# A change to a kernel

A Trainium2 kernel in raw Bass. Each change is traced through the code before it is run; then its result is given, and at the end why.

## The inputs

From the reference program:

~~~python
D_MODEL = 1024
BATCH = 1
SEQ = 1024
DEPTH = 1
DEC_BATCH = 8
DEC_SEQ = 8
PAST_LEN = 8192
PAGE_SIZE = 128
CONV_DIM = D_MODEL // 2
CONV_W = 3
GLA_HEADS = 4
GLA_DK = D_MODEL // 2
GLA_DV = D_MODEL
GLA_HEAD_K = GLA_DK // GLA_HEADS
GLA_HEAD_V = GLA_DV // GLA_HEADS
GLA_GATE_RANK = 16
GLA_GATE_TAU = 16.0
GLA_CHUNK = 16
PEER_HEADS = 8
PEER_NKEYS = 128
PEER_EXPERTS = PEER_NKEYS * PEER_NKEYS
PEER_QDIM = 256
PEER_HALF = PEER_QDIM // 2
PEER_TOPK = 16
PEER_BLOCK = 128
N_MOD = 6
EPS = 1e-6
IN_SIZES = (CONV_DIM, CONV_DIM, CONV_DIM, GLA_DK, GLA_DK, GLA_DV, GLA_DV, D_MODEL, D_MODEL, GLA_GATE_RANK)
W_IN_COLS = sum(IN_SIZES)
kernel_name = "hybrid_conv_gla_peer_decoder_step"
_drawn_inputs = setup_inputs
def setup_inputs(seed: int = 0) -> dict:
    key = jax.random.key(seed)
    ks = jax.random.split(key, 26)
    def nrm(k, shape, scale):
        return jax.random.normal(k, shape, jnp.float32) * scale
    def gain(k, width):
        return 1.0 + nrm(k, (DEPTH, width), 0.05)
    return {
        'x_prompt': nrm(ks[0], (BATCH, SEQ, D_MODEL), 1.0),
        'x_sample': nrm(ks[1], (DEC_BATCH, DEC_SEQ, D_MODEL), 1.0),
        'c_prompt': nrm(ks[2], (BATCH, D_MODEL), 1.0),
        'c_sample': nrm(ks[3], (DEC_BATCH, D_MODEL), 1.0),
        'state_conv': nrm(ks[4], (DEPTH, DEC_BATCH, CONV_W - 1, CONV_DIM), 1.0),
        'state_gla': nrm(ks[5], (DEPTH, DEC_BATCH, GLA_HEADS, GLA_HEAD_K, GLA_HEAD_V), 1.0),
        'norm_mix_pre': gain(ks[6], D_MODEL),
        'norm_mix_post': gain(ks[7], D_MODEL),
        'norm_ffn_pre': gain(ks[8], D_MODEL),
        'norm_ffn_post': gain(ks[9], D_MODEL),
        'w_ada': nrm(ks[10], (DEPTH, D_MODEL, N_MOD * D_MODEL), 0.5 * D_MODEL ** -0.5),
        'b_ada': nrm(ks[11], (DEPTH, N_MOD * D_MODEL), 0.02),
        'w_in': nrm(ks[12], (DEPTH, D_MODEL, W_IN_COLS), D_MODEL ** -0.5),
        'conv_w': nrm(ks[13], (DEPTH, CONV_W, CONV_DIM), CONV_W ** -0.5),
        'conv_b': nrm(ks[14], (DEPTH, CONV_DIM), 0.02),
        'w_alpha': nrm(ks[15], (DEPTH, GLA_GATE_RANK, GLA_DK), GLA_GATE_RANK ** -0.5),
        'b_alpha': nrm(ks[16], (DEPTH, GLA_DK), 0.1),
        'gla_norm_w': gain(ks[17], GLA_DV),
        'w_proj_a': nrm(ks[18], (DEPTH, CONV_DIM, D_MODEL), CONV_DIM ** -0.5),
        'w_proj_b': nrm(ks[19], (DEPTH, GLA_DV, D_MODEL), GLA_DV ** -0.5),
        'w_out': nrm(ks[20], (DEPTH, D_MODEL, D_MODEL), D_MODEL ** -0.5),
        'peer_wq': nrm(ks[21], (DEPTH, D_MODEL, PEER_HEADS * PEER_QDIM), D_MODEL ** -0.5),
        'peer_subkeys': nrm(ks[22], (DEPTH, PEER_HEADS, 2, PEER_NKEYS, PEER_HALF), PEER_HALF ** -0.5),
        'peer_u': nrm(ks[23], (DEPTH, PEER_EXPERTS, D_MODEL), D_MODEL ** -0.5),
        'peer_v': nrm(ks[24], (DEPTH, PEER_EXPERTS, D_MODEL), PEER_HEADS ** -0.5),
    }
def setup_inputs(seed=0):
    import zlib
    import numpy as np
    out = dict(_drawn_inputs(seed))
    spreads = {}
    factors = {'norm_ffn_post': 3.907, 'conv_b': 2.772}
    for name, (base, spread) in spreads.items():
        noise = np.random.default_rng([zlib.crc32(name.encode()), seed]).standard_normal(out[name].shape)
        drawn = base * np.exp(spread * noise) if base else spread * noise
        out[name] = __import__('jax').numpy.asarray(drawn.astype(out[name].dtype))
    for name, factor in factors.items():
        out[name] = (out[name] * factor).astype(out[name].dtype)
    return out
~~~

## The kernel

This version passes the check below. Parts that the changes do not touch are left out, as marked.

~~~python
import numpy as np
import concourse.bass as bass
from concourse import mybir
from concourse.alu_op_type import AluOpType as ALU
from contextlib import ExitStack
F32 = mybir.dt.float32
F32R = mybir.dt.float32r
BF16 = mybir.dt.bfloat16
U32 = mybir.dt.uint32
ACT = mybir.ActivationFunctionType
AX = mybir.AxisListType
P = 128
D = 1024
KD = D // P
SEQ = 1024
NSEQ, LSEQ = 8, 8
T = SEQ + NSEQ * LSEQ
NC = 1 + NSEQ
NT = -(-T // P)
TAIL = T - (NT - 1) * P
NST = NT - 1 + NSEQ
TB = [(0, 384), (384, 384), (768, 320)]
CC = D // 2 // P
CW = 3
H, DK, DV = 4, 128, 256
RANK = 16
TAU = 16.0
LV = 7
# ... lines 29 to 38 left out
class Steps:
    def __init__(self, eng, sem, base=0):
        self.eng, self.sem, self.base, self.n = eng, sem, base, 0
    def __call__(self, ins, passed=None):
# ... lines 43 to 45 left out
        if passed is not None:
            self.eng.sem_inc(passed, 1)
# ... lines 48 to 57 left out
    for kind, (n, size) in enumerate([(P, P), (TAIL, LSEQ)]):
# ... lines 59 to 91 left out
def project3(nc, banks, w_hi, w_lo, rhs_hi, rhs_lo, nk):
    for bank, (t0, n) in zip(banks, TB):
        for k in range(nk):
            hi, lo = rhs_hi[:, k, t0:t0 + n], rhs_lo[:, k, t0:t0 + n]
            nc.tensor.matmul(bank[:, 0:n], w_hi[:, k, :], hi, start=(k == 0), stop=False)
            nc.tensor.matmul(bank[:, 0:n], w_hi[:, k, :], lo, start=False, stop=False)
            last = nc.tensor.matmul(bank[:, 0:n], w_lo[:, k, :], hi, start=False, stop=(k == nk - 1))
        yield last
def split(nc, pool, hi, lo, raw, high, low, count):
    nc.gpsimd.tensor_copy(hi, raw).then_inc(high, 1)
    pool.wait_ge(high, count)
    nc.gpsimd.tensor_tensor(lo, raw, hi.bitcast(F32), ALU.subtract).then_inc(low, 1)
# ... lines 104 to 113 left out
        for bank, (t0, n) in zip(banks, TB):
# ... lines 115 to 117 left out
def norm_roots(nc, act, s, banks, root, eps, width=D, base=0):
    for bank, (t0, n) in zip(banks, TB):
        nc.scalar.activation(root[:, t0:t0 + n], bank[:, 0:n], ACT.Ln, bias=eps[:, 0:1],
                             scale=1.0 / width).then_inc(s["logged"], 1)
    act.wait_ge(s["logged"], base + len(TB))
    nc.scalar.activation(root[:, :], root[:, :], ACT.Exp, scale=-0.5).then_inc(s["rooted"], 1)
def norm_sems(sc, tag=""):
    return {n: sc.sem(tag + n) for n in ("squared", "summed", "logged", "rooted")}
def modulate(nc, step, out, src, rstd, tmp, gain, shift, done, chunks=range(KD)):
    for k in chunks:
# ... lines 128 to 136 left out
        nc.vector.tensor_tensor(otail, tail, per_sequence(shift[:, k, 1:NC]), ALU.add).then_inc(done, 1)
def condition_phase(nc, A, G):
    with Scope(nc, "cond") as sc:
# ... lines 140 to 142 left out
        h_hi, h_lo = G["h_hi"], G["h_lo"]
# ... lines 144 to 156 left out
        row_mm, row_out, kept = (sc.sem(n) for n in "row_mm row_out kept".split())
        small_in, w_in = sc.sem("small_in"), [sc.sem(f"w_in{b}") for b in range(NBUF)]
        sig, silu, w_used, r_out, t_mm, mod_out, own, ready, done, high, low, rows_ready = (sc.sem(n) for n in (
            "sig silu w_used r_out t_mm mod_out own ready done high low rows_ready").split())
        ns = norm_sems(sc)
        PS = G["PS"]
# ... lines 163 to 185 left out
        def _(pool):
# ... lines 187 to 189 left out
            nc.gpsimd.memset(G["ident"][:, :], 0.0).then_inc(ready, 1)
            pool.wait_ge(ready, 4)
            nc.gpsimd.affine_select(out=G["ident"][:, :], in_=G["ident"][:, :], compare_op=ALU.not_equal,
                                    fill=1.0, base=0, pattern=[[-1, P]], channel_multiplier=1).then_inc(ready, 1)
# ... lines 194 to 199 left out
        def _(act):
            def raise_chunk(k):
                act.wait_ge(done, k + 1)
                nc.scalar.activation(h_hi[:, k, :], x[:, k, :], ACT.Copy).then_inc(high, 1)
            act.wait_ge(small_in, 48)
            nc.scalar.activation(sc_c[:], c[:], ACT.Sigmoid).then_inc(sig, 1)
            for n in range(NL):
                act.wait_ge(w_used, n + 1)
                if n >= 2:
                    act.wait_ge(t_mm, n - 1)
                nc.scalar.activation(rows_mod[:, n % 2, :], PS[0:NC, n % 2, 0:WN], ACT.Copy).then_inc(r_out, 1)
# ... lines 211 to 220 left out
            for q in range(NROW):
                act.wait_ge(row_mm, q + 1)
                first = 2 * (q % 2)
                nc.scalar.activation(lines[:, q, :], PS[0:NC, first:first + 2, :].rearrange("c b d -> c (b d)"),
                                     ACT.Copy).then_inc(row_out, 1)
        @block.tensor
        def _(pe):
            pe.wait_ge(ready, 6)
            pe.wait_ge(silu, 1)
            def transposes(n):
                pe.wait_ge(r_out, n + 1)
# ... lines 232 to 236 left out
                last.then_inc(t_mm, 1)
            for n in range(NL):
                pe.wait_ge(w_in[n % NBUF], 16 * (n // NBUF) + 16)
                if n >= 2:
                    pe.wait_ge(r_out, n - 1)
# ... lines 242 to 256 left out
                    last = nc.tensor.transpose(PS[0:NC, first + k // 4, k % 4 * P:(k % 4 + 1) * P], src[:, k, :], G["ident"][:, :])
                last.then_inc(row_mm, 1)
        @block.vector
        def _(dve):
            step = Steps(dve, own)
            dve.wait_ge(sig, 1)
            nc.vector.tensor_tensor(sc_c[:], sc_c[:], c[:], ALU.mult).then_inc(silu, 1)
# ... lines 264 to 274 left out
            for n in range(NL):
                if n >= FIRST:
                    modulate(nc, step, x, x, root, tmp, gain[:, 0], shift[:, 0], done, chunks=(n - FIRST,))
                dve.wait_ge(t_mm, n + 1)
                nc.vector.tensor_tensor(mod[:, n * NF:(n + 1) * NF, :],
                                        PS[:, 2 + n % 2, 0:NF * NC].rearrange("p (b c) -> p b c", c=NC),
                                        bias[:, n * NF:(n + 1) * NF][:, :, None].broadcast_to([P, NF, NC]),
                                        ALU.add).then_inc(mod_out, 1)
                if n == FIRST - 1:
# ... lines 284 to 286 left out
                    dve.wait_ge(ns["rooted"], 1)
            dve.wait_ge(mod_out, NL)
            dve.wait_ge(t_mm, NL)
# ... lines 290 to 293 left out
            dve.sem_inc(rows_ready, 1)
def heads_phase(nc, A, G):
    with Scope(nc, "gla") as sc:
        NW = 6
        NSLOT = 4
        SLOT = (0, 1, 2, 3, 0, 1)
        h_hi, h_lo, PS = G["h_hi"], G["h_lo"], G["PS"]
        w = sc.sb("w", [P, 2, KD, P])
        w_hi, w_lo = sc.sb("w_hi", [P, NSLOT, KD, P], F32R), sc.sb("w_lo", [P, NSLOT, KD, P], F32R)
# ... lines 303 to 307 left out
        v = sc.sb("v", [P, NT, DV])
        g_hi, g_lo = sc.sb("g_hi", [P, NT, DK], F32R), sc.sb("g_lo", [P, NT, DK], F32R)
        soft = sc.sb("soft", [P, NT, DK])
# ... lines 311 to 313 left out
        E = sc.sb("E", [P, 2, LV + 2, P])
        Qc = sc.sb("Qc", [P, 3, P])
        decayed = sc.sb("decayed", [P, 4])
        least = r[:].rearrange("p e t -> p (e t)")[:, 0:NT * DK].rearrange("p (t d) -> p t d", d=DK)
        sT = sc.sb("sT", [P, P])
        kT = sc.sb("kT", [P, P])
        seq_rows = sc.sb("seq_rows", [TAIL, NSEQ])
        S = sc.sb("S", [P, DV])
        Ss = sc.sb("Ss", [P, NSEQ, DV])
        odd = Ss[:].rearrange("p s e -> p (s e)").rearrange("p (n l i) -> p n l i", n=2, i=P)
        Q2 = (sc.sb("Q", [P, LV, P]), odd[:, 0, 0:LV])
        K2 = (sc.sb("K", [P, LV + 1, P]), odd[:, 1, 0:LV + 1])
        sums, pairs = sc.sb("sums", [P, LV + 2, P], F32R), sc.sb("pairs", [P, LV + 1, P])
        sums_s, pairs_s = sc.sb("sums_s", [TAIL, LV + 2, TAIL], F32R), sc.sb("pairs_s", [TAIL, LV + 1, TAIL])
        SUMS, PAIRS = (sums, sums_s), (pairs, pairs_s)
        prod = soft[:, 0:LV + 1, :]
        kTs = E[0:TAIL, 1, 0:NSEQ, :]
        sg = v[:].rearrange("p t e -> p (t e)")[:, 0:2 * T].rearrange("p (e t) -> p e t", e=2)
        flat = soft[:].rearrange("p t d -> p (t d)")[:, 0:T]
# ... lines 333 to 345 stand in the diff
            sp.sem_inc(M["o_free"], 1)
            sp.dma_start(w_low, A["w_low"]).then_inc(M["low_in"], 16)
            def bring(i, b):
                sp.dma_start(w[:, b % 2], A["w_heads"][i, b]).then_inc(w_in[b % 2], 16)
            for b in range(2):
                bring(0, b)
# ... lines 352 to 356 left out
            for b in range(2, NW):
                sp.wait_ge(M["low_part"], b - 1)
                bring(0, b)
# ... lines 360 to 362 left out
            def put(i):
                sp.wait_ge(M["st_out"], NST * (i + 1))
                sp.dma_start(A["out_gla_p"][i], S[:]).then_inc(M["st_saved"], 16)
                sp.dma_start(A["out_gla_s"][i], Ss[:]).then_inc(M["st_saved"], 16)
                sp.wait_ge(M["st_saved"], 32 * (i + 1))
                sp.sem_inc(M["st_free"], 1)
                sp.wait_ge(M["normed"], 2 * (i + 1))
# ... lines 370 to 379 stand in the diff
                    bring(i, b)
                sp.wait_ge(M["ob_saved"], 16 * len(PARTS) * i)
                sp.sem_inc(M["o_free"], 1)
            states(H - 1)
# ... lines 384 to 386 left out
        def _(pool):
            pool.wait_ge(M["low_in"], 16)
            split(nc, pool, lw_hi[:], lw_lo[:], w_low[:], M["lw_high"], M["lw_low"], 1)
            with pool.Fori(0, H) as i:
                for b in range(NW):
                    pool.wait_ge(w_in[b % 2], 16 * (NW // 2 * i + b // 2) + 16)
                    if b < 2:
                        pool.wait_ge(M["r_mm"], 6 * i + 3 * b + 3)
# ... lines 395 to 398 left out
                    pool.sem_inc(M["passed"], 1)
                    split(nc, pool, w_hi[:, SLOT[b]], w_lo[:, SLOT[b]], w[:, b % 2], M["high"], M["low_part"], NW * i + b + 1)
        @block.tensor
        def _(pe):
            pe.sem_inc(M["r_mm"], 6)
            pe.sem_inc(M["v_mm"], NT)
# ... lines 405 to 413 left out
            with pe.Fori(0, H) as i:
                pe.wait_ge(M["low_part"], NW * i + 1)
                for last in project3(nc, [bank(0), bank(1), bank(2)], w_hi[:, 0], w_lo[:, 0], h_hi, h_lo, KD):
                    last.then_inc(M["q_mm"], 1)
                pe.wait_ge(M["low_part"], NW * i + 2)
                pe.wait_ge(M["rooted"], i + 1)
                for last in project3(nc, [bank(3), bank(4), bank(5)], w_hi[:, 1], w_lo[:, 1], h_hi, h_lo, KD):
                    last.then_inc(M["k_mm"], 1)
                pe.wait_ge(M["q_out"], 3 * i + 3)
                for t, n, _ in tiles:
                    last = nc.tensor.matmul(PS[:, t // 4, t % 4 * DK:(t % 4 + 1) * DK],
                                            low[:, col(t):col(t) + P], w_alpha[:, bass.ds(i * DK, DK)],
                                            start=True, stop=True)
                last.then_inc(M["z_mm"], 1)
                pe.wait_ge(M["low_part"], NW * i + 4)
                pe.wait_ge(M["k_out"], 3 * i + 3)
                for t, n, _ in tiles:
                    if t >= 3:
                        pe.wait_ge(M["v_out"], NT * i + t - 2)
                    out = PS[0:n, 3 + t % 3, 0:DV]
                    for kk in range(KD):
                        hi, lo = h_hi[:, kk, col(t):col(t) + n], h_lo[:, kk, col(t):col(t) + n]
                        nc.tensor.matmul(out, hi, w_hi[:, 2:4, kk, :], start=(kk == 0), stop=False)
                        nc.tensor.matmul(out, hi, w_lo[:, 2:4, kk, :], start=False, stop=False)
# ... lines 438 to 452 stand in the diff
                    for b in range(3):
                        out = PS[:, b, 0:384].rearrange("p (l i) -> p l i", l=3)[:, :, 0:n]
                        mask = SUMS[kind][0:n, 3 * b:3 * b + 3, 0:n]
                        nc.tensor.matmul(out, g_hi[0:n, t, :], mask, start=True, stop=False)
                        last = nc.tensor.matmul(out, g_lo[0:n, t, :], mask, start=False, stop=True)
                    last.then_inc(M["e_mm"], 1)
                def results(t, n, kind):
                    if t >= 1:
                        pe.wait_ge(M["st_out"], NST * i + t)
                        pe.wait_ge(M["o_out"], NT * i + t)
                    for e in range(2) if t >= 1 else ():
                        nc.tensor.matmul(PS[:, 6, e * P:e * P + n], S[:, e * P:(e + 1) * P], Qc[:, t % 3, 0:n],
                                         start=(e == 0), stop=False, skip_group_check=True)
                    pe.wait_ge(M["s_red"], NT * i + t + 1)
                    for e in range(2):
                        last = nc.tensor.matmul(PS[:, 6, e * P:e * P + n], v[0:n, t, e * P:(e + 1) * P],
                                                sT[0:n, 0:n], start=(t == 0 and e == 0), stop=True,
# ... lines 470 to 485 stand in the diff
                        lhs = K[:, l, 0:n] if l < LV else k[:, col(t):col(t) + n]
                        rhs = Q[:, l, 0:n] if l < LV else q[:, col(t):col(t) + n]
                        last = nc.tensor.matmul(PS[0:n, 3 + l // 4, l % 4 * P:l % 4 * P + n], lhs, rhs,
                                                start=True, stop=True)
                    last.then_inc(M["s_mm"], 1)
                    if t >= 1:
# ... lines 492 to 497 stand in the diff
                pe.wait_ge(M["st_in"], 16 * i + 16)
                for e in range(2):
                    last = nc.tensor.matmul(PS[:, 6, e * P:e * P + n], v[0:n, t, e * P:(e + 1) * P],
                                            sT[0:n, 0:n], start=True, stop=False)
                    for s in range(NSEQ):
                        last = nc.tensor.matmul(PS[:, 6, e * P + s * LSEQ:e * P + (s + 1) * LSEQ],
                                                Ss[:, s, e * P:(e + 1) * P],
# ... lines 505 to 517 stand in the diff
                        last = nc.tensor.matmul(PS[:, 3 + b, 0:n], G["ones"][:, :], src[:, t0:t0 + n],
                                                start=(e == 0), stop=(e == 1))
                last.then_inc(M["sums"], 1)
        @block.scalar
        def _(act):
            act.sem_inc(M["rooted"], 1)
            act.wait_ge(M["small_in"], 112)
            nc.scalar.activation(sums[:], E[:, 0], ACT.Copy).then_inc(M["masks_set"], 1)
            nc.scalar.activation(sums_s[:], E[0:TAIL, 1, :, 0:TAIL], ACT.Copy).then_inc(M["masks_set"], 1)
            act.wait_ge(M["masks_set"], 2)
            with act.Fori(0, H) as i:
                for b, (t0, n) in enumerate(TB):
                    act.wait_ge(M["q_mm"], 3 * i + 1 + b)
                    nc.scalar.activation(q[:, t0:t0 + n], PS[:, b, 0:n], ACT.Copy,
                                         scale=float(DK) ** -0.5).then_inc(M["q_out"], 1)
                steps = Steps(act, M["act_own"], 4 * i)
                act.wait_ge(M["z_min"], 2 * i + 2)
                full = PS[:, 0:2, :].rearrange("p b (t d) -> p (b t) d", d=DK)
                nc.scalar.activation(soft[:, 0:NT - 1, :], full, ACT.Abs).then_inc(M["z_abs"], 1)
                nc.scalar.activation(soft[0:TAIL, NT - 1, :], PS[0:TAIL, 2, 0:DK], ACT.Abs).then_inc(M["z_abs"], 1)
# ... lines 538 to 542 left out
                for t, n, _ in tiles:
                    act.wait_ge(M["v_mm"], NT * i + t + 1 + NT)
                    nc.scalar.activation(v[0:n, t, :], PS[0:n, 3 + t % 3, 0:DV], ACT.Copy).then_inc(M["v_out"], 1)
                    if t == 3:
                        act.wait_ge(M["g_ready"], 4 * i + 2)
# ... lines 548 to 557 stand in the diff
                        act.wait_ge(M["qk"], 3 * (NT * i + t - 2) + 3)
                    src = PS[:, 0:3, 0:384].rearrange("p b (l i) -> p b l i", l=3)[:, :, :, 0:n]
                    dst = E[:, t % 2].rearrange("p (b l) i -> p b l i", l=3)[:, :, :, 0:n]
                    nc.scalar.activation(dst, src, ACT.Exp).then_inc(M["e_exp"], 1)
                def output(t, n, kind):
                    act.wait_ge(M["o_mm"], NT * i + t + 1)
                    if t == 0:
                        act.wait_ge(M["o_free"], i + 1)
                    nc.scalar.activation(o[:, :, col(t):col(t) + n],
                                         PS[:, 6, 0:2 * P].rearrange("p (e i) -> p e i", e=2)[:, :, 0:n],
# ... lines 568 to 582 stand in the diff
                act.wait_ge(M["sums"], i + 1)
                norm_roots(nc, act, {"logged": M["logged"], "rooted": M["rooted"]}, [bank(3), bank(4), bank(5)], flat,
                           G["eps"], DV, 3 * i)
                act.wait_ge(M["st_mm"], NST * (i + 1))
                nc.scalar.activation(sg, r[:], ACT.Sigmoid).then_inc(M["r_sig"], 1)
        @block.vector
        def _(dve):
# ... lines 590 to 593 left out
            for b, (t0, n) in enumerate(TB):
                last = nc.vector.tensor_copy(low[0:RANK, t0:t0 + n], PS[0:RANK, b, 0:n])
            last.then_inc(M["low_ready"], 1)
            OWN = 4
            with dve.Fori(0, H) as i:
                step = Steps(dve, M["own"], OWN * i + 1)
                for b, (t0, n) in enumerate(TB):
                    dve.wait_ge(M["k_mm"], 3 * i + 1 + b)
                    nc.vector.tensor_copy(k[:, t0:t0 + n], PS[:, 3 + b, 0:n]).then_inc(M["k_out"], 1)
                dve.wait_ge(M["z_mm"], i + 1)
                full = PS[:, 0:2, :].rearrange("p b (t d) -> p (b t) d", d=DK)
                nc.vector.tensor_scalar(least[:, 0:NT - 1, :], full, 0.0, 1.0 / TAU, ALU.min, ALU.mult).then_inc(M["z_min"], 1)
                nc.vector.tensor_scalar(least[0:TAIL, NT - 1, :], PS[0:TAIL, 2, 0:DK], 0.0, 1.0 / TAU,
                                        ALU.min, ALU.mult).then_inc(M["z_min"], 1)
# ... lines 608 to 611 left out
                for gg, low_z, _, _ in parts:
                    nc.vector.scalar_tensor_tensor(out=gg, in0=gg, scalar=-1.0 / TAU, in1=low_z, op0=ALU.mult,
                                                   op1=ALU.add).then_inc(M["g_ready"], 1)
                dve.wait_ge(M["g_high"], 2 * i + 2)
# ... lines 616 to 618 left out
                def decay(t, n, kind):
                    tok, Et, Q, K = slice(col(t), col(t) + n), E[:, t % 2], Q2[t % 2], K2[t % 2]
                    dve.wait_ge(M["e_exp"], NT * i + t + 1)
                    if t >= 4:
                        dve.wait_ge(M["st_out"], NST * i + t - 3)
                    if t < NT - 1:
                        nc.vector.tensor_copy(decayed[:, t % 4:t % 4 + 1], Et[:, LV, n - 1:n])
                    nc.vector.tensor_tensor(Q[:, :, 0:n], Et[:, 0:LV, 0:n],
                                            q[:, None, tok].broadcast_to([P, LV, n]), ALU.mult).then_inc(M["qk"], 1)
                    nc.vector.tensor_tensor(K[:, 0:LV, 0:n], Et[:, 0:LV, 0:n],
                                            k[:, None, tok].broadcast_to([P, LV, n]), ALU.mult).then_inc(M["qk"], 1)
                    nc.vector.tensor_tensor(Qc[:, t % 3, 0:n], Et[:, LV, 0:n], q[:, tok], ALU.mult)
                    nc.vector.tensor_tensor(K[:, LV, 0:n], Et[:, LV + 1, 0:n], k[:, tok], ALU.mult).then_inc(M["qk"], 1)
# ... lines 632 to 642 stand in the diff
                decay(*tiles[1])
                for t, n, kind in tiles:
                    dve.wait_ge(M["s_mm"], NT * i + t + 1)
                    if t >= 1:
                        dve.wait_ge(M["s_red"], NT * i + t)
                    nc.vector.tensor_tensor(prod[0:n, :, 0:n],
# ... lines 649 to 658 stand in the diff
                        decay(*tiles[t + 2])
                Et = E[:, (NT - 1) % 2]
                dve.wait_ge(M["t_out"], NT * i + NT)
                nc.vector.tensor_tensor(kTs, kT[0:n, None, :].broadcast_to([n, NSEQ, DK]),
                                        seq_rows[:, :, None].broadcast_to([n, NSEQ, DK]),
                                        ALU.mult).then_inc(M["kts"], 1)
                for s in range(NSEQ):
# ... lines 666 to 672 stand in the diff
                    step(nc.vector.tensor_tensor(o[:, e, :], o[:, e, :], flat, ALU.mult))
                dve.wait_ge(M["r_sig"], i + 1)
                for e in range(2):
                    step(nc.vector.tensor_tensor(r[:, e, :], r[:, e, :], sg[:, e, :], ALU.mult))
                    nc.vector.scalar_tensor_tensor(out=o[:, e, :], in0=o[:, e, :], scalar=gnorm[:, bass.ds(2 * i + e, 1)],
                                                   in1=r[:, e, :], op0=ALU.mult, op1=ALU.mult).then_inc(M["normed"], 1)
                dve.wait_ge(M["normed"], 2 * i + 2)
                assert step.n == OWN
BLOCKS = ((0, 3), (3, 6), (6, 9))
BT = 4
FRONT = 4
class Part:
    def __init__(self, index, first, last):
        self.index, self.tiles = index, range(first, last)
        self.rows = [rows(ORDER[u]) for u in self.tiles]
        self.at = [sum(self.rows[:i]) for i in range(len(self.rows))]
        self.n = sum(self.rows)
# ... lines 690 to 692 left out
PARTS = [Part(i, a, b) for i, (a, b) in enumerate(BLOCKS)]
class Stream:
    def __init__(self, sc, sources, raws=2, pairs=4):
        self.sources, self.raws, self.pairs = sources, raws, pairs
        self.raw = sc.sb("w", [P, raws, KD, P])
        self.hi, self.lo = sc.sb("w_hi", [P, pairs, KD, P], F32R), sc.sb("w_lo", [P, pairs, KD, P], F32R)
        self.landed = [sc.sem(f"w_in{b}") for b in range(raws)]
        self.high, self.low, self.used = sc.sem("w_high"), sc.sem("w_low"), sc.sem("w_used")
    def bring(self, sp, i):
        if i < len(self.sources):
            if i >= self.raws:
                sp.wait_ge(self.low, i - self.raws + 1)
            src = self.sources[i]
            sp.dma_start(self.raw[:, i % self.raws, 0:src.shape[1]], src).then_inc(self.landed[i % self.raws], 16)
    def make_high(self, nc, act, i):
        if i < len(self.sources):
# ... lines 709 to 712 left out
            nc.scalar.activation(self.hi[:, i % self.pairs, 0:nk], self.raw[:, i % self.raws, 0:nk], ACT.Copy).then_inc(self.high, 1)
# ... lines 714 to 719 left out
    def start(self, nc, sp=None, act=None, pool=None):
# ... lines 721 to 727 left out
    def product(self, nc, pe, i, out, x, between):
        nk = self.sources[i].shape[1]
        w_hi, w_lo = self.hi[:, i % self.pairs], self.lo[:, i % self.pairs]
# ... lines 731 to 739 left out
class Halves:
# ... lines 741 to 743 left out
        self.hi, self.lo = sc.sb(f"{tag}_hi", [P, chunks, n], F32R), sc.sb(f"{tag}_lo", [P, chunks, n], F32R)
# ... lines 745 to 752 left out
    def make_high(self, nc, act, g):
        here = slice(g * self.group, (g + 1) * self.group)
        act.wait_ge(self.landed[g % self.slots], 16 * (g // self.slots + 1))
        nc.scalar.activation(self.hi[:, here, :], self.raw[:, g % self.slots], ACT.Copy).then_inc(self.high, 1)
# ... lines 757 to 761 left out
class Gather:
    NUV, NZ, ND, NH, AHEAD = 10, 3, 4, 6, 4
    def __init__(self, nc, A, G, sc):
        self.nc, self.A, self.G, self.PS = nc, A, G, G["PS"]
# ... lines 766 to 774 left out
        self.M = {n: sc.sem(n) for n in names}
# ... lines 776 to 783 left out
        self.before = [next(n for n, k in enumerate(self.tokens) if k[0] == u) for u in range(NT)] + [T]
# ... lines 785 to 792 left out
    def steps(self, engine, upto, end=T):
# ... lines 794 to 809 left out
        nc, M, PS = self.nc, self.M, self.PS
# ... lines 811 to 828 left out
        nc, M, PS = self.nc, self.M, self.PS
# ... lines 830 to 843 left out
        nc, M = self.nc, self.M
# ... lines 845 to 856 left out
    def emptied(self, act, u):
        m = rows(ORDER[u])
        act.wait_ge(self.M["v_mm"], self.before[u + 1] // BT)
        if u:
            act.wait_ge(self.M["y_saved"], 16 * u)
        self.nc.scalar.activation(self.y[0:m, :], self.PS[0:m, 2:4, :].rearrange("p b d -> p (b d)"), ACT.Copy).then_inc(self.M["y_out"], 1)
    def dots(self, dve, upto):
        nc, M, PS = self.nc, self.M, self.PS
        for n in self.steps("dve", upto):
# ... lines 866 to 877 left out
            if e == BT - 1:
                dve.wait_ge(M["dotted"], 2 * n + 2)
                nc.vector.tensor_tensor(self.pre[:, d, :], self.halves[:, d, 0, :], self.halves[:, d, 1, :],
                                        ALU.add).then_inc(M["summed"], 1)
        if self.at["dve"] == T and upto >= T:
            self.weigh(dve, T // BT - 1)
    def weigh(self, dve, q):
# ... lines 885 to 891 left out
        self.nc.vector.tensor_tensor(self.zw[:, z:z + BT, GR - 1].rearrange("p (c j) -> p c j", c=cs),
                                     self.ge[:, q % self.ND, :].rearrange("p (c j) -> p c j", c=cs), gate,
                                     ALU.mult).then_inc(self.M["weighed"], 1)
    def turn(self, sp, upto):
        nc, M, A = self.nc, self.M, self.A
        for n in self.steps("sp", upto):
# ... lines 898 to 914 left out
        self.lo, self.hi, self.steps = lo, hi, steps
# ... lines 916 to 922 left out
def mix_phase(nc, A, G, part, gat, w, w0, a_in, lo, hi):
    with Scope(nc, f"mix{part.index}") as sc:
        n, NP = part.n, part.prompt
        PS = G["PS"]
# ... lines 927 to 935 left out
        small_in, a_out, v_out, own, tails, kept = (sc.sem(q) for q in "small_in a_out v_out own tails kept".split())
        s_saved = [sc.sem(f"s_saved{b}") for b in range(2)]
        block = sc.block()
        bank = lambda j: PS[:, FRONT + j % 4, 0:n]
# ... lines 940 to 978 left out
        def _(pe):
            gat.spread(pe, turns.before())
            for j in range(NJ):
                if j >= 4 and by_act(j - 4):
                    pe.wait_ge(a_out, acts(j - 4))
                elif j >= 4:
                    pe.wait_ge(v_out, vecs(j - 4))
                w.product(nc, pe, w0 + j, bank(j), h, lambda k, nk: gat.spread(pe, turns.within(j, k, nk)))
        @block.scalar
        def _(act):
# ... lines 989 to 993 left out
            for j in range(NJ):
                gat.gelu(act, turns.upto(j))
                if by_act(j):
                    act.wait_ge(w.used, w0 + j + 1)
                    if j < NCONV:
                        if j:
                            act.wait_ge(v_out, vecs(j - 2))
                        nc.scalar.activation(cg[:, :], bank(j), ACT.Copy).then_inc(a_out, 1)
                    else:
# ... lines 1003 to 1005 left out
                        nc.scalar.activation(sig[:, d % 2, q, :], bank(j), ACT.Sigmoid).then_inc(a_out, 1)
                w.make_high(nc, act, w0 + j + w.pairs)
        @block.vector
        def _(dve):
# ... lines 1010 to 1014 left out
            for j in range(NJ):
                gat.dots(dve, turns.upto(j))
                c = j // 3
                if j < NCONV and j % 3 == 1:
# ... lines 1019 to 1031 left out
                    ins.then_inc(v_out, 1)
                    dve.wait_ge(v_out, vecs(j))
# ... lines 1034 to 1045 left out
                if j < NCONV and j % 3 == 2:
                    dve.wait_ge(w.used, w0 + j + 1)
                    nc.vector.tensor_tensor(a_in[:, c, :], y[:, :], bank(j), ALU.mult).then_inc(v_out, 1)
                    dve.wait_ge(v_out, vecs(j))
class Resident:
    def __init__(self, sc, tag, chunks, n, raw):
        self.chunks, self.raw = chunks, raw
        self.hi, self.lo = sc.sb(f"{tag}_hi", [P, chunks, n], F32R), sc.sb(f"{tag}_lo", [P, chunks, n], F32R)
# ... lines 1054 to 1056 left out
    def make_high(self, nc, act):
        nc.scalar.activation(self.hi[:], self.raw[:], ACT.Copy).then_inc(self.high, 1)
# ... lines 1059 to 1061 left out
def merge_phase(nc, A, G, part, gat, w, w0, a_in, lo, hi):
    with Scope(nc, f"merge{part.index}") as sc:
        n, PS = part.n, G["PS"]
# ... lines 1065 to 1073 left out
        bank = lambda j: PS[:, FRONT + j % 4, 0:n]
# ... lines 1075 to 1120 left out
        def _(dve):
# ... lines 1122 to 1125 left out
            for j in range(NJ):
# ... lines 1127 to 1131 left out
                nc.vector.tensor_tensor(sig[:, d % 2, q, :], bank(j), sig[:, d % 2, q, :], ALU.mult).then_inc(part_out, 1)
                if q:
# ... lines 1134 to 1136 left out
                    nc.vector.tensor_tensor(merged[:, d % 2, :], sig[:, d % 2, 0, :], sig[:, d % 2, 1, :], ALU.add).then_inc(done, 1)
def out_phase(nc, A, G, part, gat, w, w0, m_rows, lo, hi):
    with Scope(nc, f"out{part.index}") as sc:
        n, PS = part.n, G["PS"]
# ... lines 1141 to 1147 left out
        bank = lambda j: PS[0:part.rows[j % nt], FRONT + j % 4, 0:WC]
# ... lines 1149 to 1168 left out
        def _(pe):
            gat.spread(pe, turns.before())
            for j in range(NJ):
# ... lines 1172 to 1177 left out
                for k in range(KD):
                    pe.wait_ge(x.low, x.lows(k))
                    w_hi, w_lo = w.hi[:, at:at + 2, k, :], w.lo[:, at:at + 2, k, :]
# ... lines 1181 to 1183 left out
                    if k == KD - 1:
                        last.then_inc(G["m_mm"], 1)
                        if i == nt - 1:
                            pe.wait_ge(G["m_mm"], part.m_before + j + 1)
                            pe.sem_inc(w.used, 2)
                    gat.spread(pe, turns.within(j, k + 1, KD))
        @block.scalar
        def _(act):
# ... lines 1192 to 1194 left out
            for j in range(NJ):
# ... lines 1196 to 1198 left out
                nc.scalar.activation(m_rows[0:part.rows[i], i, q * WC:(q + 1) * WC], bank(j), ACT.Copy).then_inc(m_out, 1)
# ... lines 1200 to 1209 left out
def norm_phase(nc, A, G, part, gat, m_rows, lo, hi):
    with Scope(nc, f"norm{part.index}") as sc:
        PS, nt = G["PS"], len(part.tiles)
        R = part.rows
# ... lines 1214 to 1221 left out
        gb_in, squared, logged, rooted, own, x2_done, h2_done = (sc.sem(q) for q in (
            "gb_in squared logged rooted own x2_done h2_done").split())
        x_in = [sc.sem(f"x_in{i}") for i in range(nt)]
        one, two, three, four, x2_saved, p_saved, t_mm, t_out, t_saved = (sc.sem(q) for q in (
# ... lines 1226 to 1233 left out
        def _(sp):
# ... lines 1235 to 1243 left out
            for j in range(NJ):
# ... lines 1245 to 1250 left out
                if stage == 2:
# ... lines 1252 to 1254 left out
                    sp.wait_ge(t_out, 2 * i + 2)
# ... lines 1256 to 1273 left out
        def _(pe):
            gat.spread(pe, turns.before())
            for j in range(NJ):
                stage, i = divmod(j, nt)
                gat.spread(pe, turns.upto(j))
                if stage == 2:
                    pe.wait_ge(h2_done, i + 1)
                    for e in range(2):
                        if i >= 2:
                            pe.wait_ge(t_out, 2 * (i - 2) + e + 1)
# ... lines 1284 to 1286 left out
                        last.then_inc(t_mm, 1)
        @block.scalar
        def _(act):
            def roots(q, i):
                act.wait_ge(squared, q * nt + i + 1)
                nc.scalar.activation(root[0:R[i], q, i:i + 1], ss[0:R[i], q, i:i + 1], ACT.Ln, bias=G["eps"][0:R[i], 0:1],
                                     scale=1.0 / D).then_inc(logged, 1)
                act.wait_ge(logged, q * nt + i + 1)
                nc.scalar.activation(root[0:R[i], q, i:i + 1], root[0:R[i], q, i:i + 1], ACT.Exp, scale=-0.5).then_inc(rooted, 1)
            gat.gelu(act, turns.before())
            for j in range(NJ):
# ... lines 1298 to 1301 left out
                else:
# ... lines 1303 to 1306 left out
                    nc.scalar.activation(first[0:R[i], :], x[0:R[i], i, :], ACT.Copy).then_inc(one, 1)
                    for e in range(2):
                        act.wait_ge(t_mm, 2 * i + e + 1)
                        if i and e == 0:
                            act.wait_ge(t_saved, 16 * i)
                        nc.scalar.activation(hT[:, 4 * e:4 * e + 4, 0:R[i]],
                                             PS[:, FRONT + 2 * (i % 2) + e, :].rearrange("p (k t) -> p k t", k=4)[:, :, 0:R[i]],
                                             ACT.Copy).then_inc(t_out, 1)
# ... lines 1315 to 1349 left out
def keys_phase(nc, A, G, part, gat, w, w0, best, place, lo, hi):
    with Scope(nc, f"keys{part.index}") as sc:
        n, PS = part.n, G["PS"]
        R, nt = part.rows, len(part.tiles)
        raw = sc.sb("raw", [P, nt, KD, P])
        h_hi, h_lo = sc.sb("h_hi", [P, KD, n], F32R), sc.sb("h_lo", [P, KD, n], F32R)
# ... lines 1356 to 1462 left out
        self.hi, self.lo, self.low, self.tiles = hi, lo, low, tiles
    def lows(self, k):
        return self.tiles
def pick_phase(nc, A, G, part, gat, best, place, lo, hi):
    with Scope(nc, f"pick{part.index}") as sc:
        PS, nt = G["PS"], len(part.tiles)
# ... lines 1469 to 1478 left out
        own, d_out, e_out, r_mm, r_out = (sc.sem(q) for q in "own d_out e_out r_mm r_out".split())
# ... lines 1480 to 1504 left out
                        last = nc.tensor.transpose(PS[:, FRONT, e * P:(e + 1) * P], route[:, e, :], G["ident"][:, :])
# ... lines 1506 to 1580 left out
def last_phase(nc, A, G, gat):
    with Scope(nc, "fin") as sc:
# ... lines 1583 to 1586 left out
        gain_in, squared, logged, rooted, scaled, done = (sc.sem(q) for q in "gain_in squared logged rooted scaled done".split())
# ... lines 1588 to 1595 left out
        R = [rows(t) for t in ORDER]
        mine = lambda u: gat.y[0:R[u], :] if u == NT - 1 else y[0:R[u], u % 2, :]
        @block.sync
        def _(sp):
# ... lines 1600 to 1602 left out
            def bring(u):
                if u >= 2:
                    sp.wait_ge(saved[u % 2], 16 * (u // 2))
                if u < NT - 1:
                    sp.wait_ge(gat.M["y_saved"], 16 * u + 16)
                    sp.dma_start(y[0:R[u], u % 2, :], A["y"][u, 0:R[u], :]).then_inc(y_in[u % 2], 16)
                sp.dma_start(x2[0:R[u], u % 2, :], A["x2"][u, 0:R[u], :]).then_inc(x2_in[u % 2], 16)
# ... lines 1610 to 1687 left out
def hybrid_decoder(nc, A):
    with Scope(nc, "all") as top:
        G = {"PS": top.ps("PS", [P, 8, 512])}
# ... lines 1691 to 1695 left out
            G["h_hi"], G["h_lo"] = route.sb("h_hi", [P, KD, T], F32R), route.sb("h_lo", [P, KD, T], F32R)
# ... lines 1697 to 1800 left out
~~~

## The check

Each version is built for the chip and then run in the instruction-level simulator with its race detector on. The run must end, and the outputs must be finite and agree with the reference within bounds. A version can fail by a data race, a semaphore race, a deadlock, NaN or inf, wrong values, a read of memory that it has not written, or a refusal by the build. The simulator fills memory that was never written with NaN and refuses most reads of bytes that still belong to an earlier tile.

## Change 1, to the kernel above

~~~diff
--- before.py
+++ after.py
@@ -333,13 +333,19 @@
         names = ("small_in low_in low_ready low_mm q_mm k_mm q_out k_out z_mm z_min z_abs g_ready v_mm v_out r_mm r_out r_sig "
                  "e_mm e_exp qk s_mm s_red t_mm t_out o_mm o_out st_mm st_out kts st_in st_saved st_free "
                  "sq_ready sums own act_own scaled normed o_free ob_saved high low_part passed lw_high lw_low "
-                 "logged rooted masked masks_set g_high").split()
+                 "logged rooted masked halved masks_set g_high").split()
         M = {n: sc.sem(n) for n in names}
         w_in = [sc.sem(f"w_in{b}") for b in range(2)]
         block = sc.block()
         bank = lambda b: PS[:, b]
         tiles = [(t, rows(t), 0 if t < NT - 1 else 1) for t in range(NT)]
         assert NT % 2
+        PIECES = [(e, t0, n) for e in range(2) for t0, n in TB]
+        FILL = [12] + [3] * (NT - 1) + [4, 8]
+        filled = [sum(FILL[:j]) for j in range(len(FILL) + 1)]
+        assert filled[-1] == len(PIECES) * KD
+        r_bank = lambda p: PS[:, (5, 7)[p % 2], 0:PIECES[p][2]]
+        ST, KT = PS[:, 6, DV:2 * DV], PS[:, 2, 3 * P:4 * P]
         @block.sync
         def _(sp):
             sp.sem_inc(M["st_free"], 1)
@@ -370,10 +376,13 @@
                 for part in PARTS:
                     sp.dma_start(A["ob"][part.index, :, bass.ds(i, 1), :, 0:part.n], o[:, None, :, part.first:part.first + part.n]).then_inc(M["ob_saved"], 16)
             with sp.Fori(1, H) as i:
-                for b in range(4):
+                for b in range(2):
                     sp.wait_ge(M["low_part"], NW * i + b - 1)
                     bring(i, b)
                 states(i - 1)
+                for b in range(2, 4):
+                    sp.wait_ge(M["low_part"], NW * i + b - 1)
+                    bring(i, b)
                 put(i - 1)
                 for b in range(4, NW):
                     sp.wait_ge(M["low_part"], NW * i + b - 1)
@@ -438,15 +447,22 @@
                         last = nc.tensor.matmul(out, lo, w_hi[:, 2:4, kk, :], start=False, stop=(kk == KD - 1))
                     last.then_inc(M["v_mm"], 1)
                 pe.wait_ge(M["z_abs"], 2 * i + 2)
-                for b in range(2):
-                    pe.wait_ge(M["low_part"], NW * i + 5 + b)
-                    if b:
-                        pe.wait_ge(M["v_out"], NT * i + NT)
-                    for last in project3(nc, [bank(3 * b), bank(3 * b + 1), bank(3 * b + 2)], w_hi[:, b], w_lo[:, b],
-                                         h_hi, h_lo, KD):
-                        last.then_inc(M["r_mm"], 1)
-                pe.wait_ge(M["r_out"], 6 * i + 6)
                 pe.wait_ge(M["g_ready"], 4 * i + 4)
+                def fill(j):
+                    for s in range(filled[j], filled[j + 1]):
+                        p, kk = divmod(s, KD)
+                        e, t0, size = PIECES[p]
+                        if kk == 0:
+                            if t0 == 0:
+                                pe.wait_ge(M["low_part"], NW * i + 5 + e)
+                            if p >= 2:
+                                pe.wait_ge(M["r_out"], 6 * i + p - 1)
+                        hi, lo = h_hi[:, kk, t0:t0 + size], h_lo[:, kk, t0:t0 + size]
+                        nc.tensor.matmul(r_bank(p), w_hi[:, e, kk, :], hi, start=(kk == 0), stop=False)
+                        nc.tensor.matmul(r_bank(p), w_hi[:, e, kk, :], lo, start=False, stop=False)
+                        last = nc.tensor.matmul(r_bank(p), w_lo[:, e, kk, :], hi, start=False, stop=(kk == KD - 1))
+                        if kk == KD - 1:
+                            last.then_inc(M["r_mm"], 1)
                 def exponents(t, n, kind):
                     if t >= 1:
                         pe.wait_ge(M["e_exp"], NT * i + t)
@@ -470,16 +486,18 @@
                                                 skip_group_check=True)
                     last.then_inc(M["o_mm"], 1)
                     pe.wait_ge(M["t_out"], NT * i + t + 1)
-                    nc.tensor.matmul(PS[:, 7, 0:DV], kT[0:n, :], v[0:n, t, :],
+                    nc.tensor.matmul(ST, kT[0:n, :], v[0:n, t, :],
                                      start=True, stop=True).then_inc(M["st_mm"], 1)
                 exponents(*tiles[0])
                 exponents(*tiles[1])
+                pe.wait_ge(M["v_out"], NT * i + NT)
+                fill(0)
                 for t, n, kind in tiles:
                     Q, K = Q2[t % 2], K2[t % 2]
                     pe.wait_ge(M["qk"], 3 * (NT * i + t) + 3)
                     if t >= 1:
                         pe.wait_ge(M["t_out"], NT * i + t)
-                    nc.tensor.transpose(PS[:, 5, 0:DK], K[:, LV, :], G["ident"][:, :]).then_inc(M["t_mm"], 1)
+                    nc.tensor.transpose(KT, K[:, LV, :], G["ident"][:, :]).then_inc(M["t_mm"], 1)
                     if t >= 1:
                         pe.wait_ge(M["masked"], NT * i + t)
                     for l in range(LV + 1):
@@ -492,6 +510,7 @@
                         results(*tiles[t - 1])
                     if t + 2 < NT:
                         exponents(*tiles[t + 2])
+                    fill(t + 1)
                 t, n, kind = tiles[NT - 1]
                 pe.wait_ge(M["s_red"], NT * i + t + 1)
                 pe.wait_ge(M["o_out"], NT * i + t)
@@ -505,13 +524,15 @@
                                                 Qc[:, t % 3, s * LSEQ:(s + 1) * LSEQ],
                                                 start=False, stop=(s == NSEQ - 1))
                 last.then_inc(M["o_mm"], 1)
+                fill(NT + 1)
                 pe.wait_ge(M["kts"], i + 1)
                 pe.wait_ge(M["masked"], NT * i + NT)
                 for s in range(NSEQ):
                     pe.wait_ge(M["st_out"], NST * i + NT - 1 + max(s - 1, 0))
-                    nc.tensor.matmul(PS[:, 7 if s % 2 else 4, 0:DV], kTs[:, s, :], v[0:n, t, :],
+                    nc.tensor.matmul(ST if s % 2 else PS[:, 4, 0:DV], kTs[:, s, :], v[0:n, t, :],
                                      start=True, stop=True).then_inc(M["st_mm"], 1)
                 pe.wait_ge(M["sq_ready"], i + 1)
+                pe.wait_ge(M["r_out"], 6 * i + 6)
                 pe.wait_ge(M["st_out"], NST * (i + 1))
                 for b, (t0, n) in enumerate(TB):
                     for e, src in enumerate((q, k)):
@@ -548,10 +569,11 @@
                         nc.scalar.activation(g_hi[:, 0:NT - 1, :], soft[:, 0:NT - 1, :], ACT.Copy).then_inc(M["g_high"], 1)
                         nc.scalar.activation(g_hi[0:TAIL, NT - 1, :], soft[0:TAIL, NT - 1, :],
                                              ACT.Copy).then_inc(M["g_high"], 1)
-                for b in range(6):
-                    act.wait_ge(M["r_mm"], 6 * i + b + 1 + 6)
-                    t0, n = TB[b % 3]
-                    nc.scalar.activation(r[:, b // 3, t0:t0 + n], PS[:, b, 0:n], ACT.Copy).then_inc(M["r_out"], 1)
+                def emptied(j):
+                    for p in range(filled[j] // KD, filled[j + 1] // KD):
+                        e, t0, size = PIECES[p]
+                        act.wait_ge(M["r_mm"], 6 * i + p + 1 + 6)
+                        nc.scalar.activation(r[:, e, t0:t0 + size], r_bank(p), ACT.Copy).then_inc(M["r_out"], 1)
                 def exps(t, n, kind):
                     act.wait_ge(M["e_mm"], NT * i + t + 1)
                     if t >= 2:
@@ -568,15 +590,18 @@
                                          ACT.Copy).then_inc(M["o_out"], 1)
                 exps(*tiles[0])
                 exps(*tiles[1])
+                emptied(0)
                 for t, n, kind in tiles:
                     if t >= 1:
                         output(*tiles[t - 1])
                         act.wait_ge(M["st_mm"], NST * i + t)
                     act.wait_ge(M["t_mm"], NT * i + t + 1)
-                    nc.scalar.activation(kT[0:n, :], PS[0:n, 5, 0:DK], ACT.Copy).then_inc(M["t_out"], 1)
+                    nc.scalar.activation(kT[0:n, :], KT[0:n, :], ACT.Copy).then_inc(M["t_out"], 1)
                     if t + 2 < NT:
                         exps(*tiles[t + 2])
+                    emptied(t + 1)
                 output(*tiles[NT - 1])
+                emptied(NT + 1)
                 act.wait_ge(M["o_out"], NT * i + NT)
                 nc.scalar.activation(q[:, :], o[:, 0, :], ACT.Square)
                 nc.scalar.activation(k[:, :], o[:, 1, :], ACT.Square).then_inc(M["sq_ready"], 1)
@@ -632,11 +657,11 @@
                 def state(t, n, kind):
                     dve.wait_ge(M["st_mm"], NST * i + t + 1)
                     if t == 0:
-                        nc.vector.tensor_copy(S[:, :], PS[:, 7, 0:DV]).then_inc(M["st_out"], 1)
+                        nc.vector.tensor_copy(S[:, :], ST).then_inc(M["st_out"], 1)
                     else:
                         dve.wait_ge(M["st_out"], NST * i + t)
                         nc.vector.scalar_tensor_tensor(out=S[:, :], in0=S[:, :], scalar=decayed[:, t % 4:t % 4 + 1],
-                                                       in1=PS[:, 7, 0:DV], op0=ALU.mult,
+                                                       in1=ST, op0=ALU.mult,
                                                        op1=ALU.add).then_inc(M["st_out"], 1)
                 decay(*tiles[0])
                 dve.wait_ge(M["st_free"], i + 1)
@@ -649,10 +674,13 @@
                                             PS[0:n, 3:5, :].rearrange("p b (l i) -> p (b l) i", i=P)[:, :, 0:n],
                                             PAIRS[kind][0:n, :, 0:n], ALU.mult).then_inc(M["masked"], 1)
                     dve.wait_ge(M["masked"], NT * i + t + 1)
+                    for d, width in enumerate((4, 2)):
+                        nc.vector.tensor_tensor(prod[0:n, 0:width, 0:n], prod[0:n, 0:width, 0:n], prod[0:n, width:2 * width, 0:n],
+                                                ALU.add).then_inc(M["halved"], 1)
+                        dve.wait_ge(M["halved"], 2 * (NT * i + t) + d + 1)
                     if t >= 1:
                         dve.wait_ge(M["o_mm"], NT * i + t)
-                    nc.vector.tensor_reduce(sT[0:n, 0:n], prod[0:n, :, 0:n].rearrange("p l i -> p i l"), AX.X,
-                                            ALU.add).then_inc(M["s_red"], 1)
+                    nc.vector.tensor_tensor(sT[0:n, 0:n], prod[0:n, 0, 0:n], prod[0:n, 1, 0:n], ALU.add).then_inc(M["s_red"], 1)
                     if t >= 1:
                         state(*tiles[t - 1])
                     if t + 2 < NT:
@@ -666,7 +694,7 @@
                     dve.wait_ge(M["st_mm"], NST * i + NT + s)
                     nc.vector.scalar_tensor_tensor(out=Ss[:, s, :], in0=Ss[:, s, :],
                                                    scalar=Et[:, LV, (s + 1) * LSEQ - 1:(s + 1) * LSEQ],
-                                                   in1=PS[:, 7 if s % 2 else 4, 0:DV], op0=ALU.mult,
+                                                   in1=ST if s % 2 else PS[:, 4, 0:DV], op0=ALU.mult,
                                                    op1=ALU.add).then_inc(M["st_out"], 1)
                 dve.wait_ge(M["rooted"], i + 2)
                 for e in range(2):
~~~

### Trace

1. The hunks in order.
 - Names: semaphore `halved`; `PIECES`, `FILL`, `filled`; `r_bank` (banks 5 and 7); `ST` (bank 6, columns 256:512); `KT` (bank 2, columns 384:512).
 - SP: `states(i - 1)` moves between the loads of b=0,1 and b=2,3.
 - PE: the r projection block and its `r_out` wait go; `fill(j)` is added.
 - PE `results`: state product to `ST`. The `v_out` wait and `fill(0)` come before the tiles.
 - PE tiles: transpose into `KT`, `fill(t + 1)` at the end. Tail: `fill(NT + 1)`, `ST` for odd s, `r_out` wait before the sums.
 - ACT: the r copies become `emptied(j)`, and `kT` is copied from `KT`.
 - DVE: `state` reads `ST`; the reduce becomes three adds with `halved`; odd s reads `ST`.

2. Fill arithmetic. NT=9 and KD=8, so `FILL` = 12, eight 3s, 4, 8, which sums to 48 = 6·8. `filled` = 0,12,15,18,21,24,27,30,33,36,40,48. Tiles call fill(1) to fill(9), and fill(10) follows. `emptied` handles p0 at j=0, p1 at j=2, p2 at j=4, p3 at j=7, p4 at j=9, p5 at j=10. Every piece is copied once, and its `r_mm` increment comes from the fill with the same j.

3. Is a piece's bank overwritten early? For p>=2, `pe.wait_ge(M["r_out"], 6 * i + p - 1)` means piece p-2 has left the same bank. p=4 starts at s=32 in fill(7) and needs r_out 6i+3, given by emptied(4). p=5 starts in fill(10) and needs 6i+4, given by emptied(7). Bank 5 held v tiles, and `v_out` at NT*i+NT precedes fill(0). The closing sums write banks 3 to 5 after r_out 6i+6. These orders hold.

4. `r` also holds `least`. PE waits `g_ready` 4i+4 before any fill, so DVE's reads of `least` finish before `r_mm` lets ACT write r. ACT's Sigmoid of r comes after `sums`, which follows PE's wait on r_out 6i+6. No stale read there.

5. Can the SP order deadlock? Pool's b=1 conversion for head i waits r_mm 6i+6, the last piece of head i-1. That is fill(10), placed after PE's `st_in` wait. SP would be stuck if b=3, waiting low_part 6i+2, stood before `states(i - 1)`; it now stands after. Loads b=0,1 wait only low_part 6i-1 and 6i, both from the previous head's conversions. The body of `states` is left out. With the printed lines the loop advances: fill(10) needs low_part 6(i-1)+6 and r_out 6(i-1)+4, both earlier.

6. Cross waits of PE and ACT. ACT tile t: output(t-1), st_mm, KT copy, exps(t+2), emptied(t+1). PE tile t: transpose, scores, results(t-1), exponents(t+2), fill(t+1). ACT's copy for t_mm NT*i+t+1 needs the transpose and, through output(t-1) and the st_mm wait before it, PE's results(t-1), which waits for ACT's earlier copy and outputs and for DVE's `s_red` and `st_out`; and each fill precedes the matching `emptied`. No cycle appears.

7. The sum tree. `prod` has 8 levels: width 4 adds 4:8 into 0:4, width 2 adds 2:4 into 0:2, then 0+1. `halved` is awaited at 2(NT*i+t)+1 and +2, with only DVE incrementing: 1, 2 at the first tile, 17, 18 at the last of head 0. All eight terms are included. In-place output covers exactly its first input, and `sT` still waits o_mm. Correct.

8. Accumulation bits in bank 6. `ST` with start=True clears bits of the whole bank. It is issued after both o halves are finished, and the next o group begins with start on e=0, leaving e=1 to overwrite. At the tail, e=1's start comes after e=0's group is complete. Values survive.

9. Bank 6 across engines. In `results(t-1)`, `last.then_inc(M["o_mm"], 1)` releases ACT's `output`, which reads columns 0:256. PE then waits only `t_out` NT*i+t, which ACT gave before, and issues the `ST` matmul into columns 256:512 of the same bank on all 128 partitions. Is any `o_out` wait between? The `o_out` wait in `results` is for the preceding tile, before the o matmuls. For t=0 in head 0: o_mm=1, t_out=1 already held, and `ST` is written while ACT's copy for o_mm>=1 may run. Nothing orders them. The Trainium skill's page on PSUM says two engines on one bank and quadrant collide even at disjoint columns, and that guarding must be by bank. Previously the state product used bank 7, so this pair did not share a bank.

10. Same bank, DVE against ACT. `state(t-1)` waits st_mm and reads `ST`; `output(t-1)` waits o_mm and reads o. Neither waits for the other. The same skill page counts read against read as a collision. The older code kept such readers apart: ACT waits `z_min` before its Abs reads the z banks DVE has read.

11. Bank 2. `exponents(1)` signals e_mm=2 and ACT's exps(1) reads banks 0 to 2. PE's transpose for t=0 waits qk 3, which needs e_exp 1 only, so it may write `KT` in bank 2 during exps(1). At a middle tile t=4, exponents(6) waits e_exp 9i+6, given by exps(5), issued before ACT's KT copy of t=4. PE may then write bank 2 while ACT reads `KT`. fill(t+1) usually spends time before the next transpose, but time is no order.

12. Tail. For s=1 PE writes `ST` after st_out NST*i+8, with no o_out wait, while output(8) may be reading bank 6. It is the same kind of conflict.

13. Weighing. Fill bookkeeping, the SP order, the sum tree and the accumulation bits hold up. Several same-bank pairs lack an order, and the `ST` write directly behind o_mm is met first with near-certain overlap, in the first head. Columns are disjoint, so only a detector working by bytes would let it through. The forecast is a PSUM bank conflict reported as a data race.

Verdict before the run: it fails with a data race (chance of passing: 24 in 100).

### Result

The version failed with a data race.

~~~text
PsumBankConflict: PSUM bank conflict (core 0): PE WRITE(all_PS) and the earlier Activation READ(all_PS) both use PSUM bank 2, partitions 0-31, and nothing orders them: the earlier instruction is Activation instruction #61 and engine PE is only synchronized with Activation instructions through #60.
Prior Instruction I-1991 : ACT Activation wait:S[gla_e_mm]>=R[Activation_tmp_1988] out=[dt.float32@gla_E_set+1152:[[2304, 128], [1, 1152]]] in=[dt.float32@all_PS_set:[[4096, 128], [512, 3], [1, 384]], 0, 1, 0] func=ActivationFunctionType.Exp  update:S[gla_e_exp]++1
Current Instruction I-1432 :  PE Matmult wait:S[gla_qk]>=R[PE_tmp_1429] out=[dt.float32@all_PS_set+1408:[[4096, 128], [1, 128]]] in=[dt.float32@all_ident_set:[[128, 128], [1, 128]], dt.float32@gla_K_set+896:[[1024, 128], [1, 128]]] start_tensor_calc=True stop_tensor_calc=True is_transpose=True tile_size=(128, 128) tile_position=(0, 0)  update:S[gla_t_mm]++1
~~~

## Trying a fix

Step 11 found this. Activation #61, I-1991, is `exps(1)`: its output starts at E+1152. PE's I-1432 is the first `KT` transpose, at column 1408 in bank 2. Its `qk` wait covers only `exps(0)`, through #60. Steps 9, 10 and 12 name bank 6's sister pairs.

~~~diff
--- before.py
+++ after.py
@@ -487,4 +487,5 @@
                     last.then_inc(M["o_mm"], 1)
                     pe.wait_ge(M["t_out"], NT * i + t + 1)
+                    pe.wait_ge(M["o_out"], NT * i + t + 1)
                     nc.tensor.matmul(ST, kT[0:n, :], v[0:n, t, :],
                                      start=True, stop=True).then_inc(M["st_mm"], 1)
@@ -498,4 +499,5 @@
                     if t >= 1:
                         pe.wait_ge(M["t_out"], NT * i + t)
+                    pe.wait_ge(M["e_exp"], NT * i + min(t + 2, NT))
                     nc.tensor.transpose(KT, K[:, LV, :], G["ident"][:, :]).then_inc(M["t_mm"], 1)
                     if t >= 1:
@@ -510,4 +512,5 @@
                         results(*tiles[t - 1])
                     if t + 2 < NT:
+                        pe.wait_ge(M["t_out"], NT * i + t + 1)
                         exponents(*tiles[t + 2])
                     fill(t + 1)
@@ -515,4 +518,5 @@
                 pe.wait_ge(M["s_red"], NT * i + t + 1)
                 pe.wait_ge(M["o_out"], NT * i + t)
+                pe.wait_ge(M["st_out"], NST * i + t)
                 pe.wait_ge(M["st_in"], 16 * i + 16)
                 for e in range(2):
@@ -528,4 +532,5 @@
                 pe.wait_ge(M["kts"], i + 1)
                 pe.wait_ge(M["masked"], NT * i + NT)
+                pe.wait_ge(M["o_out"], NT * i + NT)
                 for s in range(NSEQ):
                     pe.wait_ge(M["st_out"], NST * i + NT - 1 + max(s - 1, 0))
~~~

The `e_exp` and `t_out` waits separate both directions in bank 2. In bank 6, `o_out` precedes each `ST` write, and the tail's `st_out` wait lets `state(7)` finish reading before the last o matmuls. Each awaited instruction needs only PE work issued earlier, so no cycle appears. All waits name counts already produced within the head. The remaining risk is a left-out line or another fault hidden behind the first conflict. Chance of passing: 85 in 100.

The patched version passed the check.

The pass confirms that the five waits end the reported bank 2 conflict and that no deadlock follows; the patched version was not run on a chip. The patch cures the fault and gives up only overlaps. This run did not test the bank 6 waits alone. "Each awaited instruction needs only PE work issued earlier" is false: `output(0)` also waits for SP's `o_free`. "Counts already produced" is false too: PE may have to wait for each.

## Why change 1 failed

The message names the bank and the partitions, not the columns. The deciding rule is in the Trainium skill's PSUM page: two engines on one bank and quadrant collide at any columns, and the hardware does not arbitrate. The earlier kernel transposed into bank 5, outside the banks that `exps` reads. A chip would be exposed whenever the two overlap; `fill(0)` may hide this pair in time (not run).

The trace in hindsight. The forecast was right, and step 11 holds the reported pair.

Step 13 is false: the `ST` write "is met first". `results(0)` runs in PE's trip t = 1, after the transpose of trip 0.

Steps 9, 10 and 12 named further unordered pairs on bank 6. The failing run stopped before confirming them. The patched version orders each through new `o_out` waits ahead of the `ST` writes.

The trace missed one: the tail's o matmuls could write bank 6 while `state(7)` reads `ST`, since `s_red` 9i+9 precedes `state(7)` on DVE. The patched version adds `pe.wait_ge(M["st_out"], NST * i + t)` there, with t = 8.

Step 5 left `states` unseen; the patched version keeps that SP order and passed.

To carry over. When a change moves a PSUM result into spare columns of a bank already in use, list every other engine's access to that bank in the same 32-partition quadrants, at any columns, and find an order for each pair; disjoint columns and intervening matmuls give no order.
